# A change to a kernel

A Trainium2 kernel in raw Bass. Each change is traced through the code before it is run; then its result is given, and at the end why.

## The inputs

From the reference program:

~~~python
D_MODEL = 1024
BATCH = 1
SEQ = 512
DEPTH = 2
D_FF = 2816
MLSTM_HEADS = 4
MLSTM_HEAD_DIM = 64
MLSTM_WIDTH = MLSTM_HEADS * MLSTM_HEAD_DIM
MLSTM_CHUNK = 64
SSM_HEADS = 8
SSM_HEAD_DIM = 64
SSM_WIDTH = SSM_HEADS * SSM_HEAD_DIM
SSM_STATE = 128
SSM_GROUPS = 2
SSM_CONV = 4
SSM_CONV_DIM = SSM_WIDTH + 2 * SSM_GROUPS * SSM_STATE
SSM_CHUNK = 128
DIFF_HEADS = 4
DIFF_QK_DIM = 32
DIFF_V_DIM = 64
DIFF_WIDTH = DIFF_HEADS * DIFF_V_DIM
Q_BLOCK = 128
REL_BUCKETS = 32
REL_MAX_DIST = 128
D_MIX = MLSTM_WIDTH + SSM_WIDTH + DIFF_WIDTH
IN_SPLIT_SIZES = (MLSTM_WIDTH, MLSTM_WIDTH, MLSTM_WIDTH, MLSTM_WIDTH, MLSTM_HEADS, MLSTM_HEADS,
                  SSM_WIDTH, SSM_CONV_DIM, SSM_HEADS,
                  2 * DIFF_HEADS * DIFF_QK_DIM, 2 * DIFF_HEADS * DIFF_QK_DIM, DIFF_WIDTH)
D_IN = sum(IN_SPLIT_SIZES)
NORM_EPS = 1e-6
DEPTH_2 = 1
GRID_W = 64
CTX_LEN = 256
MIX_WIDTH = D_MODEL
DN_WIDTH = MIX_WIDTH // 2
DN_HEADS = 4
DN_HEAD_DIM = DN_WIDTH // DN_HEADS
def setup_inputs(seed=0):
    out = dict(first_inputs(seed))
    for name, value in second_inputs(seed + 1).items():
        if name != "x":
            out[name + "_2"] = value
    return out
def setup_inputs(seed=0):
    import zlib
    import numpy as np
    out = dict(_drawn_inputs(seed))
    spreads = {}
    factors = {'ssm_conv_b': 5.277,
     'ctx_2': 6.973,
     'c_ctx_2': 8.0,
     'b_mod_2': 8.0,
     'norm1_2': 8.0,
     'norm2_2': 8.0,
     'a_log_2': 3.73,
     'dn_norm_2': 8.0,
     'pool_scale_2': 4.297,
     'norm_f_2': 2.827}
    for name, (base, spread) in spreads.items():
        noise = np.random.default_rng([zlib.crc32(name.encode()), seed]).standard_normal(out[name].shape)
        drawn = base * np.exp(spread * noise) if base else spread * noise
        out[name] = __import__('jax').numpy.asarray(drawn.astype(out[name].dtype))
    for name, factor in factors.items():
        out[name] = (out[name] * factor).astype(out[name].dtype)
    return out
~~~

## The kernel

This version passes the check below. Parts that the changes do not touch are left out, as marked.

~~~python
import numpy as np
import concourse.bass as bass
import concourse.mybir as mybir
from concourse.alu_op_type import AluOpType as ALU
F32 = mybir.dt.float32
FR = mybir.dt.float32r
U32 = mybir.dt.uint32
ACT = mybir.ActivationFunctionType
AX = mybir.AxisListType.X
T = 512
D = 1024
FF = 2816
# ... lines 13 to 15 left out
EPS = 1e-6
# ... lines 17 to 19 left out
def const_arrays():
# ... lines 21 to 36 left out
    oh = ((bucket[None, :] == np.arange(32)[:, None]) & (rel >= 0)[None, :]).astype(np.float32)
    neg = np.tile(np.where(rel < 0, np.float32(-BIG), np.float32(0.0)), (128, 1))
    box = np.zeros((4, 512, 512), np.float32)
    for g, w in enumerate((2, 4, 8, 16)):
# ... lines 41 to 45 left out
        R = ((np.arange(8)[None] >= lr[:, None]) & (np.arange(8)[None] < hr[:, None])) * 1.0
        C = ((np.arange(64)[None] >= lc[:, None]) & (np.arange(64)[None] < hc[:, None])) * 1.0
        cnt = ((hr - lr)[:, None] * (hc - lc)[None, :]).astype(np.float64).reshape(512)
        K = np.kron(R, C) / cnt[:, None] - np.eye(512)
# ... lines 50 to 59 left out
    out, at = {}, 0
# ... lines 61 to 67 left out
    def tick(self, key, by=1):
        self.n += by
        assert self.value.setdefault(key, self.n) == self.n, key
        return self.sem, by
    def at(self, key):
        return self.sem, (self.value.get(key, 1) if self.k.counting else self.value[key])
# ... lines 74 to 76 left out
    def tick(self, key, by=1):
        return self.count.tick((self.name, key), by)
    def at(self, key):
        return self.count.at((self.name, key))
# ... lines 81 to 83 left out
    def wait_ge(self, *points):
        for sem, v in points:
            if self.seen.get(sem.name, 0) < v:
                self.seen[sem.name] = v
                self.h.wait_ge(sem, v)
# ... lines 89 to 92 left out
    def __init__(self, k, name, slots, before=None):
        self.slots, self.count, self.released = slots, 0, {}
        self.landed = [k.count(f"{name}{i}") for i in range(len(slots))]
        self.before = before or {}
# ... lines 97 to 99 left out
    def load(self, e, n, src, w=SLOT):
# ... lines 101 to 108 left out
    def at(self, n):
        return self.landed[n % len(self.slots)].at(n)
    def slot(self, n, w=SLOT):
        return self.slots[n % len(self.slots)][:, 0:w]
def mm(e, out, l, r, start=True, stop=True):
    return e.h.matmul(out, l, r, start=start, stop=stop)
# ... lines 115 to 120 left out
def ts(e, out, a, s1, op0, s2=None, op1=None):
    if op1 is None:
        return e.h.tensor_scalar(out, a, s1, None, op0)
    return e.h.tensor_scalar(out, a, s1, s2, op0, op1)
def stt(e, out, a, s, b, op0, op1):
    return e.h.scalar_tensor_tensor(out, a, s, b, op0, op1)
def act(e, out, a, f, bias=0.0, scale=1.0, acc=None):
    if acc is not None:
        return e.h.activation(out, a, f, bias=bias, scale=scale, accum_out=acc)
    return e.h.activation(out, a, f, bias=bias, scale=scale)
def v3(ap, a):
    return ap.rearrange("p (a b) -> p a b", a=a)
# ... lines 133 to 144 left out
class Kernel:
# ... lines 146 to 150 left out
        self.bank = [nc.alloc_psum_tensor(f"ps{i}", [128, 512], F32) for i in range(8)]
        al = self.al
        self.ring = Ring(self, "w_landed", [al(SLOT) for _ in range(NSLOT)])
        self.kst = al(128 * len(CONSTS))
        self.K = {n: self.kst[:, i * 128:(i + 1) * 128] for i, n in enumerate(CONSTS)}
# ... lines 156 to 161 left out
        self.xT = v3(al(4096), 8)
        self.hTf = al(4096)
        self.hT = v3(self.hTf, 8)
        self.rstd = al(512)
# ... lines 166 to 168 left out
        self.MOD = v3(al(96), 48)
        self.A1, self.A2, self.Ac = al(8), al(8), al(8)
        self.two = [al(512), al(512)]
        self.nacc = self.rstd
# ... lines 173 to 185 left out
    def at(self, a, n, dt=F32):
        h = self.nc.alloc_sbuf_tensor_at(f"b{self.nbuf}", [128, n], dt, offset=MEM_AT + 4 * a)
        self.nbuf += 1
        self.where[h.name] = a
        return h[:, :]
    def al(self, n):
        a = self.top
        self.top += (n + 7) // 8 * 8
        assert self.top <= self.NM, (self.top, self.NM)
        return self.at(a, n)
# ... lines 196 to 202 left out
    def col(self, n, i=0, w=1):
        return self.cols[:, self.coff[n][0] + i:self.coff[n][0] + i + w]
    def row(self, n):
        return self.rows[:, self.roff[n][0]:self.roff[n][0] + self.roff[n][1]]
    def tr(self, e, out, i):
        n = i.shape[0]
        return e.h.transpose(out, i, self.K["ident"][0:n, 0:n])
# ... lines 210 to 214 left out
        self.P, self.S, self.V, self.G = (Part(k.count(f"{kind}_{n}"), name) for n in ("sums", "acts", "vecs", "pools"))
        self.ends = []
        self.two, self.nacc, self.rstd = k.two, k.nacc, k.rstd
# ... lines 218 to 225 left out
    def __init__(self, kind, n, half, src, tag, nf=8):
        self.kind, self.n, self.half, self.src, self.tag, self.nf = kind, n, half, src, tag, nf
class Dense(Stage):
    after, presplit = None, False
# ... lines 230 to 233 left out
    def add(self, kind, src, w, tag, nf=8):
# ... lines 235 to 270 left out
        hi, lo, src = self.views(i)
# ... lines 272 to 277 left out
        hi, lo, src = self.views(i)
# ... lines 279 to 282 left out
    def fm_pe(self, e, i, bank, n, src, ready, order=range(8)):
# ... lines 284 to 302 left out
    def stat_act(self, e, k, src, there):
        n = src.shape[1]
        out = self.two[k % 2] if k else self.nacc
        e.wait_ge(there)
        if k > 2:
            e.wait_ge(self.V.at(("add", k - 2)))
        act(e, out[:, 0:n], src, ACT.Square).then_inc(*self.S.tick(("sq", k)))
    def stat_dve(self, e, k, src):
        if k == 0:
            return
        acc = self.nacc[:, 0:src.shape[1]]
        e.wait_ge(self.S.at(("sq", k)), self.S.at(("sq", 0)) if k == 1 else self.V.at(("add", k - 1)))
        tt(e, acc, acc, self.two[k % 2][:, 0:src.shape[1]], ALU.add).then_inc(*self.V.tick(("add", k)))
    def norm_pe(self, e, bank, n, there):
        e.wait_ge(there)
        mm(e, bank[:, 0:n], self.k.K["one"], self.nacc[:, 0:n]).then_inc(*self.P.tick("norm"))
    def norm_dve(self, e, bank, n):
        r = self.rstd[:, 0:n]
        e.wait_ge(self.P.at("norm"))
        ts(e, r, bank[:, 0:n], 1.0 / D, ALU.mult, EPS, ALU.add).then_inc(*self.V.tick("mean"))
        e.wait_ge(self.V.at("mean"))
        e.h.reciprocal(r, r).then_inc(*self.V.tick("recip"))
# ... lines 325 to 333 left out
    def scale_dve(self, e, n, src, dst, scale_col, shift_col=None, full=None):
# ... lines 335 to 375 left out
        self.ends = [(self.V, ("add", 7))]
# ... lines 377 to 380 left out
    def act(self, e):
        k, A, after = self.k, self.k.A, self.after
        e.h.dma_start(k.cols, A["cols"]).then_inc(*self.dma["cols"].tick(0, 16))
        for i in range(4):
            e.h.dma_start(k.xT[:, 2 * i:2 * i + 2, :], v3(A["xt"], 8)[:, 2 * i:2 * i + 2, :]).then_inc(*self.dx[i].tick(0, 16))
        e.h.dma_start(k.kst, A["k_const"]).then_inc(*self.dma["k_const"].tick(0, 16))
        e.wait_ge(self.dma["cols"].at(0))
        after.pre_act(e, 0)
        after.pre_act(e, 1)
        after.split_act(e, 0)
        for c in range(2, 8):
            after.pre_act(e, c)
        after.split_act(e, 1)
        for c in range(8):
            self.stat_act(e, c, k.xT[:, c, :], self.x_there(c))
        yield
    def dve(self, e):
        k, after = self.k, self.after
# ... lines 399 to 411 left out
        al, self.host = k.al, host
        self.oh, self.rb, self.neg = al(640), al(4), al(640)
        self.F = v3(al(2560), 4)
        self.smw, self.cs, self.tmp = al(512), v3(al(256), 8), al(16)
# ... lines 416 to 418 left out
        self.ends = [(self.V, "Ac"), (self.P, ("col", 11)), (self.dma["F_out"], 0)]
# ... lines 420 to 436 left out
        k, B = self.k, self.k.bank
# ... lines 438 to 464 left out
    def act(self, e, name, i):
        k, A = self.k, self.k.A
        if name == "begin":
            for h in range(4):
                r = slice(32 * h, 32 * h + 32)
                e.h.dma_start(self.oh[r, :], A["k_oh"]).then_inc(*self.dma["k_oh"].tick(h - 3, 16))
                e.h.dma_start(self.rb[r, :], A["rel_bias"]).then_inc(*self.dma["rel_bias"].tick(h - 3, 16))
            e.h.dma_start(self.neg, A["k_neg"]).then_inc(*self.dma["k_neg"].tick(0, 16))
            e.h.dma_start(self.smw, A["smallw"]).then_inc(*self.dma["smallw"].tick(0, 16))
            e.h.dma_start(k.sel[0:4, :], A["k_sel"]).then_inc(*self.dma["k_sel"].tick(0, 16))
            e.h.dma_start(k.rows, A["rows"]).then_inc(*self.dma["rows"].tick(0, 16))
            act(e, self.tmp, k.col("c", 0, 16), ACT.Tanh, scale=0.5).then_inc(*self.S.tick("tanh"))
        elif name == "small":
            e.wait_ge(self.dma["smallw"].at(0))
            e.h.copy(k.swh, self.smw).then_inc(*self.S.tick("swh"))
        elif name == "mod" and i % 2 == 0:
            e.wait_ge(self.P.at(("load", i)))
            if i >= 4:
                e.wait_ge(self.P.at(("col", i // 2 - 2)))
            e.h.copy(self.MR[(i // 2) % 2], k.bank[4][:, :]).then_inc(*self.S.tick(("row", i)))
        elif name == "MOD":
            self.consts(e)
# ... lines 487 to 528 left out
        self.raw, self.cn, self.ctmp, self.tile0, self.dst, self.scale = raw, n, tmp, tile0, dst, scale
# ... lines 530 to 552 left out
        act(e, y, x, ACT.Tanh, scale=0.5).then_inc(*self.S.tick(("ctanh", i)))
# ... lines 554 to 574 left out
class Delta(Stage):
    SETUP = ("soft", "beta", "decay", "cum")
    NAMES = ("ex", "kk", "tr", "lev0", "lev1", "lev2", "lev3", "lev4", "lev5", "Y", "off", "wu", "wS", "state")
    def __init__(self, k, name, nt, kT, Kt, Vt, qT, ab, O, groups, parts, al, host=None):
# ... lines 579 to 593 left out
        self.B = k.bank[8 - m:]
# ... lines 595 to 597 left out
        self.ends = [(self.V, (s, j, self.last)), (self.P, (s, j, "state")), (self.S, (s, j, "wT")), (self.G, (s, j, "mask"))]
# ... lines 599 to 614 left out
    def act(self, e, *step):
        return self.act_step(e, *step) if step else self.run(e, self.act_step)
# ... lines 617 to 629 left out
    def cs(self, step, j):
        return slice(self.tile(step, j) * 128, self.tile(step, j) * 128 + 128)
    def half(self, j):
        return (0, 64) if j < 4 else (64, 0)
    def pe_step(self, e, name, r):
        k, P, S, V, G, K = self.k, self.P, self.S, self.V, self.G, self.k.K
        nt, n8 = self.nt, 8 * self.nt
        s, J = self.rounds[r]
        R = (slice(0, 64), slice(64, 128))
# ... lines 639 to 652 left out
        for j in J if name not in self.SETUP else ():
# ... lines 654 to 666 left out
            elif name == "kk":
                kh = self.kT[:, j % 4, self.cs(s, j)]
# ... lines 669 to 722 left out
        k, P, S, V = self.k, self.P, self.S, self.V
# ... lines 724 to 776 left out
    def weights_dve(self, e, r, j):
        K, s = self.k.K, self.rounds[r][0]
# ... lines 779 to 782 left out
    def dve_step(self, e, name, r):
        k, P, S, V, G, K = self.k, self.P, self.S, self.V, self.G, self.k.K
# ... lines 785 to 872 left out
        k, S, G = self.k, self.S, self.G
# ... lines 874 to 886 left out
class Context(Conv):
    def __init__(self, k, host):
        super().__init__(k, "ctx", "ctx")
        al, self.host = k.al, host
# ... lines 891 to 896 left out
        self.two, self.rstd = [al(256), al(256)], al(256)
        self.nacc = self.rstd
# ... lines 899 to 903 left out
        self.ends = [(self.V, "S0"), (self.S, ("turn", 3)), (self.P, ("turn", 3))]
# ... lines 905 to 918 left out
    def bank(self, i):
        return self.k.bank[4 + i % 2]
    def turn(self, m):
        t = m % 2
        src, dst = (self.kT, self.Kt) if m < 2 else (self.vT, self.Vt)
# ... lines 924 to 929 left out
        k, P, S, V, B = self.k, self.P, self.S, self.V, self.k.bank
# ... lines 931 to 953 left out
    def act(self, e, name, i):
        k, P, S, V, B = self.k, self.P, self.S, self.V, self.k.bank
        if name == "load":
            e.h.dma_start(self.cT, v3(k.A["ctxt"], 8)).then_inc(*self.dma.tick(0, 16))
        elif name == "stat":
            self.stat_act(e, i, self.cT[:, i, :], self.dma.at(0))
        elif name == "rstd":
            e.wait_ge(V.at("recip"))
            act(e, self.rstd, self.rstd, ACT.Sqrt).then_inc(*S.tick("rstd"))
        elif name == "scale":
            e.wait_ge(V.at(("scaled", i)))
            e.h.copy(self.hp(i)[0], self.two[i % 2]).then_inc(*S.tick(("nhi", i)))
        elif name == "item":
            self.put_act(e, i, self.bank(i), self.host.P.at(("sum", self.at_item[i])))
        elif name == "conv":
            self.conv_act(e, i)
        elif name == "finish":
            self.finish_act(e, i)
        elif name == "turn" and i % 2:
            e.wait_ge(P.at(("turn", i)))
            e.h.copy(self.turn(i)[1], B[4 + i][:, :]).then_inc(*S.tick(("turn", i)))
    def dve(self, e, name, i):
        k, P, S, V, B = self.k, self.P, self.S, self.V, self.k.bank
# ... lines 977 to 1001 left out
            e.h.tensor_copy(self.turn(i)[1], B[4 + i][:, :]).then_inc(*V.tick(("turn", i)))
# ... lines 1003 to 1008 left out
        al = k.al
# ... lines 1010 to 1031 left out
        self.ends = [(self.V, ("add", 7)), (self.P, ("sum", self.mine[-1]))]
# ... lines 1033 to 1062 left out
    def bank(self, i):
        return self.k.bank[self.place(i) % 4]
# ... lines 1065 to 1094 left out
        k, P, S, V = self.k, self.P, self.S, self.V
# ... lines 1096 to 1125 left out
    def act(self, e):
        k, P, S, V = self.k, self.P, self.S, self.V
        self.enter(e)
        for name, i in self.steps():
            if name == "guest":
                self.guest.act(e, *i)
                yield
                continue
            tag = self.items[min(i, len(self.items) - 1)].tag
            if name == "split":
                self.split_act(e, i)
            elif name == "nsplit":
                self.after.split_act(e, i)
            elif name == "norm":
                e.wait_ge(V.at("recip"))
                act(e, k.rstd, k.rstd, ACT.Sqrt).then_inc(*S.tick("rstd"))
            elif name == "read" and tag[0] == "item":
                self.guest.act(e, *tag)
            elif name == "read" and tag[0] == "up":
                f = tag[1]
                grp = self.group(f)
                t, g = k.two[f % 2], self.g[f % 2]
                e.wait_ge(V.at(("g", f)))
                if f >= 2:
                    e.wait_ge(V.at(("alo", f - 2)))
                act(e, t, g, ACT.Tanh, scale=0.5).then_inc(*S.tick(("tanh", f)))
                e.wait_ge(V.at(("both", f)))
                if grp:
                    e.wait_ge(P.at(("sum", self.index["down", grp - 1, 7])))
                e.h.copy(self.ahi[:, f - self.f0[grp], :], t).then_inc(*S.tick(("ahi", f)))
            elif name == "read" and tag[0] == "down" and tag[1] == 3:
                d = tag[2]
                if self.pre_next:
                    self.after.pre_act(e, d)
                self.stat_act(e, d, k.xT[:, d, :], V.at(tag))
            yield
    def dve(self, e):
        k, P, S, V = self.k, self.P, self.S, self.V
# ... lines 1164 to 1205 left out
class Mixer(Dense):
# ... lines 1207 to 1209 left out
        al = k.al
# ... lines 1211 to 1241 left out
        self.order = self.EARLY + self.LATE
# ... lines 1243 to 1261 left out
        self.ends = [(self.V, ("add", 7)), (self.P, ("sum", len(self.items) - 1))]
# ... lines 1263 to 1345 left out
    def bank(self, i):
        if i >= self.np:
            return 4 + (i - self.np) % 4
        return 4 + self.nth(i) % 2
# ... lines 1350 to 1363 left out
    def pe(self, e):
        k, P, S, V, K, B = self.k, self.P, self.S, self.V, self.k.K, self.k.bank
        self.enter(e)
        for name, i in self.steps():
# ... lines 1368 to 1410 left out
            elif name == "mA":
                h, r0 = i, (i % 2) * 64
                qh, kh = self.qk[r0:r0 + 64, h // 2, :], self.qk[r0:r0 + 64, 2 + h // 2, :]
# ... lines 1414 to 1488 left out
        k, P, S, V, B = self.k, self.P, self.S, self.V, self.k.bank
# ... lines 1490 to 1520 left out
        P, S, V, B = self.P, self.S, self.V, self.k.bank
# ... lines 1522 to 1538 left out
        P, S, V, B = self.P, self.S, self.V, self.k.bank
# ... lines 1540 to 1567 left out
        k, P, S, V, B = self.k, self.P, self.S, self.V, self.k.bank
# ... lines 1569 to 1700 left out
    def dve(self, e):
        k, P, S, V, K, B = self.k, self.P, self.S, self.V, self.k.K, self.k.bank
        self.enter(e)
        for name, i in self.steps():
# ... lines 1705 to 1798 left out
            elif name == "sA":
# ... lines 1800 to 1811 left out
                for s in range(4):
# ... lines 1813 to 1816 left out
                    stt(e, E, E, self.dts[:, s, h:h + 1], self.CB[:, s, s * 128:512], ALU.mult, ALU.mult).then_inc(
# ... lines 1818 to 1828 left out
            elif name == "snorm" and i == 4:
                ms = self.sms
                e.wait_ge(S.at(("ssq", 3, 1)))
                ts(e, ms, ms, 1.0 / 256, ALU.mult, EPS, ALU.add).then_inc(*V.tick("smean"))
                e.wait_ge(V.at("smean"))
                e.h.reciprocal(ms, ms).then_inc(*V.tick("srec"))
# ... lines 1835 to 1841 left out
            elif name == "turn":
                e.wait_ge(P.at(("turn", i)), S.at(("yhi", i)))
# ... lines 1844 to 1846 left out
    def rms_dve(self, e, i, Y, ms, wrow, which, there):
        V, S, l = self.V, self.S, self.l
        ms = v3(ms, 4)
# ... lines 1850 to 1854 left out
        elif i == 4:
            e.wait_ge(V.at((which, "sq", 3)))
            e.h.tensor_reduce(ms, sq, AX, ALU.add).then_inc(*V.tick((which, "sum")))
            e.wait_ge(V.at((which, "sum")))
            ts(e, ms, ms, 1.0 / 64, ALU.mult, EPS, ALU.add).then_inc(*V.tick((which, "mean")))
            e.wait_ge(V.at((which, "mean")))
            e.h.reciprocal(ms, ms).then_inc(*V.tick("mrec" if which == "m" else "drec2"))
        else:
# ... lines 1863 to 1865 left out
            tt(e, y(t), y(t), bc, ALU.mult).then_inc(*V.tick((which, "scaled", t)))
            e.wait_ge(V.at((which, "scaled", t)))
# ... lines 1868 to 1874 left out
    def conv_dve(self, e, i, n):
        k, S, V = self.k, self.S, self.V
# ... lines 1877 to 1881 left out
        ts(e, a, o[:, 0:512], k.cols[:, w:w + 1], ALU.mult, k.col(f"cb_{self.l}", n), ALU.add).then_inc(
            *V.tick(("conv", n, 0)))
        for j in range(1, 4):
            e.wait_ge(V.at(("conv", n, j - 1)))
            stt(e, a, o[:, j:j + 512], k.cols[:, w + j:w + j + 1], a, ALU.mult, ALU.add).then_inc(*V.tick(("conv", n, j)))
        if n:
            self.silu_dve(e, n - 1)
    def silu_dve(self, e, n):
        S, V = self.S, self.V
        x = self.xbc[:, n, 3:515]
        e.wait_ge(S.at(("ctanh", n)))
        ts(e, x, x, 0.5, ALU.mult, 0.5, ALU.add).then_inc(*V.tick(("csig", n)))
        e.wait_ge(V.at(("csig", n)))
        tt(e, x, self.cvt[n % 2], x, ALU.mult).then_inc(*V.tick(("xbc", n)))
    def gate_dve(self, e, name):
        k, P, S, V, B = self.k, self.P, self.S, self.V, self.k.bank
        if name == "gates":
# ... lines 1899 to 1905 left out
            ts(e, self.u1, self.e1, 1.0, ALU.add).then_inc(*V.tick("gu"))
            e.wait_ge(V.at("gu"))
            ts(e, self.d1, self.u1, -1.0, ALU.add).then_inc(*V.tick("gd"))
# ... lines 1909 to 1913 left out
            stt(e, self.Lc, self.SPx, 0.0, self.Lc, ALU.max, ALU.add).then_inc(*V.tick("soft"))
# ... lines 1915 to 1934 left out
        elif name == "mt":
# ... lines 1936 to 1945 left out
            ts(e, lam[:, 5:6], lam[:, 4:5], self.lam_init, ALU.add).then_inc(*V.tick("lam"))
class Mixer2(Conv):
    def __init__(self, k):
        super().__init__(k, "mixb", "mixb")
        al = k.al
# ... lines 1951 to 1976 left out
        self.ends = [(self.V, "O"), (self.S, ("mT", 3)), (self.P, ("pool", 3))]
# ... lines 1978 to 2013 left out
    def turn(self, m):
        t = m % 4
        src, dst = (self.kT, self.Kt) if m < 4 else (self.vT, self.Vt)
        return [src[:, i, t * 128:t * 128 + 128] for i in range(4)], dst[:, t, :]
    def pe(self, e):
        k, P, S, V, B = self.k, self.P, self.S, self.V, self.k.bank
        self.enter(e)
        for name, i in self.steps():
# ... lines 2022 to 2042 left out
            elif name == "turn":
# ... lines 2044 to 2047 left out
                if i >= 6:
                    e.wait_ge((S if i % 2 else V).at(("turn", i - 6)))
# ... lines 2050 to 2053 left out
                p.then_inc(*P.tick(("turn", i)))
            elif name == "box":
# ... lines 2056 to 2061 left out
                else:
                    e.wait_ge(S.at(("turn", 7)), V.at(("turn", 6)))
# ... lines 2064 to 2072 left out
    def act(self, e):
        k, P, S, V, B = self.k, self.P, self.S, self.V, self.k.bank
        self.enter(e)
        e.h.dma_start(self.poolw, k.A["poolw"]).then_inc(*self.dma.tick(0, 16))
        for name, i in self.steps():
            if name == "split":
                self.split_act(e, i)
            elif name == "norm":
                self.scale_act(e, 512, self.hp)
            elif name == "sum":
                it = self.items[i]
                if it.kind == "fm":
                    c = self.conv_of(i)
                    self.put_act(e, c, B[4 + c % 2], P.at(("sum", i)))
                else:
                    e.wait_ge(P.at(("sum", i)))
                    e.h.copy(self.tok_to(i), v3(B[it.half][:, :], 2)).then_inc(*S.tick(("tok", i)))
            elif name == "finish":
                self.finish_act(e, i)
            elif name == "conv":
                self.conv_act(e, i)
            elif name == "gate":
                e.wait_ge(S.at(("tok", self.last_gate - 1 + i // 2)))
                if i >= 2:
                    e.wait_ge(V.at(("gate", i - 2)))
                act(e, k.two[i % 2], self.gate[:, i, :], ACT.Tanh, scale=0.5).then_inc(*S.tick(("gtanh", i)))
            elif name == "turn" and i % 2:
                e.wait_ge(P.at(("turn", i)))
                e.h.copy(self.turn(i)[1], B[i % 6][:, :]).then_inc(*S.tick(("turn", i)))
            elif name == "box":
                e.wait_ge(P.at(("box", i)), V.at(("conv", 11, 3)))
                e.h.copy(self.mT[:, i, :], B[2 * (i % 2)][:, :]).then_inc(*S.tick(("mT", i)))
            yield
    def dve(self, e):
        k, P, S, V, B = self.k, self.P, self.S, self.V, self.k.bank
        self.enter(e)
        e.h.memset(self.raw, 0.0).then_inc(*V.tick("zero"))
        for name, i in self.steps():
            if name == "split":
                self.split_dve(e, i)
            elif name == "norm":
                self.norm_dve(e, B[7], 512)
                self.scale_dve(e, 512, k.xT, self.hp, lambda c: k.A1[:, c:c + 1], lambda c: k.MOD[:, c, 0:1])
# ... lines 2116 to 2119 left out
            elif name == "gate":
                t, g = k.two[i % 2], self.gate[:, i, :]
                e.wait_ge(S.at(("gtanh", i)))
                ts(e, t, t, 0.5, ALU.mult, 0.5, ALU.add).then_inc(*V.tick(("gsig", i)))
# ... lines 2124 to 2128 left out
            elif name == "turn" and i % 2 == 0:
                e.wait_ge(P.at(("turn", i)))
                e.h.tensor_copy(self.turn(i)[1], B[i % 6][:, :]).then_inc(*V.tick(("turn", i)))
            elif name == "box":
                e.wait_ge(P.at(("pool", i)))
                ts(e, self.poolT[:, i, :], B[2 * (i % 2) + 1][:, :], k.col("psc", i), ALU.mult).then_inc(*V.tick(("pool", i)))
# ... lines 2135 to 2138 left out
class MixerOut(Dense):
    def __init__(self, k, m):
        super().__init__(k, "outb", "outb")
        self.m, self.nt = m, 4
        self.sq, self.ms = k.hTf[:, 0:2048], k.al(16)
# ... lines 2144 to 2149 left out
        self.ends = [(self.V, ("add", 7)), (self.P, ("sum", 7))]
# ... lines 2151 to 2156 left out
    def pe(self, e):
        k, P, S, V, B = self.k, self.P, self.S, self.V, self.k.bank
        self.enter(e)
        for c in range(4):
            for t in range(4):
                e.wait_ge(V.at(("O", t)))
                p = k.tr(e, B[c][:, t * 128:t * 128 + 128], self.m.O[:, t, c * 128:c * 128 + 128])
            p.then_inc(*P.tick(("turn", c)))
        for i in range(8):
            if i >= 2:
                e.wait_ge(V.at(("x", i - 2)))
            self.fm_pe(e, i, B[4 + i % 2], 512, self.op, lambda c: V.at(("ylo", c)))
        yield
    def act(self, e):
        k, P, S, V, B = self.k, self.P, self.S, self.V, self.k.bank
        self.enter(e)
        for c in range(16):
            act(e, self.sq[:, 128 * c:128 * c + 128], self.piece(c), ACT.Square, acc=self.ms[:, c:c + 1]).then_inc(
                *S.tick(("ssq", c)))
        e.wait_ge(V.at("recip"))
        act(e, self.ms, self.ms, ACT.Sqrt).then_inc(*S.tick("rstd"))
        self.split_act(e, 0)
        e.wait_ge(S.at(("ssq", 15)))
        for c in range(4):
            e.wait_ge(P.at(("turn", c)))
            e.h.copy(self.op(c)[0], B[c][:, :]).then_inc(*S.tick(("yhi", c)))
        for c in range(4):
            e.h.copy(self.op(4 + c)[0], self.m.poolT[:, c, :]).then_inc(*S.tick(("yhi", 4 + c)))
        self.split_act(e, 1)
        for i in range(8):
            if i + 2 < 8:
                self.split_act(e, i + 2)
            self.stat_act(e, i, k.xT[:, i, :], V.at(("x", i)))
        yield
    def dve(self, e):
        k, P, S, V, B, ms = self.k, self.P, self.S, self.V, self.k.bank, self.ms
        self.enter(e)
        e.wait_ge(S.at(("ssq", 15)))
        ts(e, ms, ms, 1.0 / 128, ALU.mult, EPS, ALU.add).then_inc(*V.tick("mean"))
        e.wait_ge(V.at("mean"))
        e.h.reciprocal(ms, ms).then_inc(*V.tick("recip"))
        e.wait_ge(S.at("rstd"))
        for t in range(4):
            for c in range(4 * t, 4 * t + 4):
                stt(e, self.piece(c), self.piece(c), ms[:, c:c + 1], k.row("dn"), ALU.mult, ALU.mult).then_inc(
# ... lines 2202 to 2205 left out
        for c in range(8):
            e.wait_ge(S.at(("yhi", c)))
            src = B[c][:, :] if c < 4 else self.m.poolT[:, c - 4, :]
            tt(e, self.op(c)[1], src, self.op(c)[0].bitcast(F32), ALU.subtract).then_inc(*V.tick(("ylo", c)))
        self.split_dve(e, 1)
        for i in range(8):
            if i + 2 < 8:
                self.split_dve(e, i + 2)
            e.wait_ge(P.at(("sum", i)))
            x = k.xT[:, i, :]
            stt(e, x, B[4 + i % 2][:, :], k.MOD[:, 16 + i, 0:1], x, ALU.mult, ALU.add).then_inc(*V.tick(("x", i)))
            self.stat_dve(e, i, x)
        yield
class Experts(Dense):
    def __init__(self, k, m):
        super().__init__(k, "exp", "exp")
        al = k.al
        spare = k.top
        k.reset(k.where[k.units.tensor.name])
        hh, hl = al(4096), al(4096)
        self.hp = k.parts(hh, hl)
# ... lines 2227 to 2232 left out
        self.yhi, self.ylo = k.fr(yef[:, 0:1024]), k.fr(yef[:, 1024:2048])
        assert k.top <= k.where[m.utf.tensor.name]
        k.reset(spare)
        self.oh = [k.fr(al(512)) for _ in range(2)]
        self.slots = [k.b4f, k.low[:, 0:SLOT], k.low[:, SLOT:2 * SLOT], m.utf, m.rawf[:, 0:SLOT]] + k.ring.slots + [
            k.hTf[:, 0:SLOT], k.hTf[:, SLOT:2 * SLOT]]
        self.idx, self.ixT = k.memu[:, 0:64], k.memu[:, 64:72]
        piece = lambda i: (hh, hl)[i // 4][:, (i % 4) * 1024:(i % 4) * 1024 + 1024]
# ... lines 2241 to 2251 stand in the diff
        k = self.k
        for i in range(5):
            self.ring.before[i] = self.delta.ends
        for i in range(4):
            old = [n for n in range(k.ring.count - 4, k.ring.count) if n % 4 == i][0]
            self.ring.before[5 + i] = k.ring.released.get(old, ())
        self.ring.before[9] = self.ring.before[10] = [(self.P, ("ht", 7))]
        for pr in range(8):
            for m, (w, half) in enumerate(self.wides()):
                for kh in range(2):
# ... lines 2262 to 2269 stand in the diff
            for c in range(4):
                kk = kh * 4 + c
                for x in range(2):
                    p = mm(e, bank[64 * x:64 * x + 64, :], src[:, kk, 64 * x:64 * x + 64], w[x][:, c, :], kk == 0, kk == 7)
            p.then_inc(*self.P.tick(("w", pr, m, kh)))
            for x in range(2):
                self.ring.released[n + x] = [(self.P, ("w", pr, m, kh))]
    def tr_pe(self, e, name, pr, h, src):
        for c in range(4):
            kk = 4 * h + c
            p = self.k.tr(e, self.k.bank[6 + h][:, c * 128:c * 128 + 128], src[:, kk * 128:kk * 128 + 128])
        p.then_inc(*self.P.tick((name, pr, h)))
    def xT_pe(self, e, pr):
        e.wait_ge(self.gat[pr].at(0))
        for h in range(2):
            if pr:
                e.wait_ge((self.S if h else self.V).at(("hidT", pr - 1, h)))
# ... lines 2287 to 2303 stand in the diff
        self.norm_pe(e, B[7], 512, self.before.V.at(("add", 7)))
        self.small_pe(e, B[0], 3, 512, self.hp)
        self.small_tr_pe(e, B[1], 4)
        for m in range(8):
            i, k0 = m // 2, 4 * (m % 2)
            if m >= 4:
                e.wait_ge(S.at(("ht", m - 4)))
            for c in range(4):
                p = k.tr(e, B[3 + m % 4][:, c * 128:c * 128 + 128], k.hT[:, k0 + c, i * 128:i * 128 + 128])
            p.then_inc(*P.tick(("ht", m)))
        e.wait_ge(V.at("aff"))
        for t in range(4):
            p = k.tr(e, B[2][0:16, t * 128:t * 128 + 128], self.lg[:, t, :])
# ... lines 2317 to 2319 left out
        for pr in range(8):
            x = pr % 2
            e.wait_ge(V.at(("xT", pr, 0)), S.at(("xT", pr, 1)))
            for m in range(4):
# ... lines 2324 to 2331 stand in the diff
                    e.wait_ge(V.at(("y", pr - 1, 6 + h)))
                else:
                    e.wait_ge((S if h else V).at(("xT", 0, h)))
                self.tr_pe(e, "hidT", pr, h, self.hid[x])
# ... lines 2336 to 2344 stand in the diff
        e.h.copy(self.xeT[pr % 2][:, 4:8, :], v3(self.k.bank[7][:, :], 4)).then_inc(*self.S.tick(("xT", pr, 1)))
    def act(self, e):
        k, P, S, V, B = self.k, self.P, self.S, self.V, self.k.bank
        self.enter(e)
        self.scale_act(e, 512, self.hp, k.hT)
        e.wait_ge(V.at("logits"))
        act(e, self.lg, self.lg, ACT.Exp).then_inc(*S.tick("exp"))
        for m in range(8):
            i, k0 = m // 2, 4 * (m % 2)
            e.wait_ge(P.at(("ht", m)))
            e.h.copy(self.ht[:, i, k0 * 128:k0 * 128 + 512], B[3 + m % 4][:, :]).then_inc(*S.tick(("ht", m)))
# ... lines 2356 to 2367 left out
        for pr in range(8):
            x = pr % 2
            for h in range(2):
                e.wait_ge(P.at(("w", pr, 2 * h, 1)))
                if pr:
                    e.wait_ge(V.at(("hid", pr - 1, h)))
                act(e, self.ex[h], B[2 * h][:, :], ACT.Tanh, scale=0.5).then_inc(*S.tick(("tanh", pr, h)))
            e.wait_ge(P.at(("hidT", pr, 1)))
            e.h.copy(self.hidT[x][:, 4:8, :], v3(B[7][:, :], 4)).then_inc(*S.tick(("hidT", pr, 1)))
            if pr < 7:
                self.xT_act(e, pr + 1)
            e.wait_ge(V.at("vT"))
            for h in range(2):
                e.wait_ge(P.at(("w", pr, 4 + h, 1)))
                if pr:
# ... lines 2383 to 2390 stand in the diff
        if pr >= 2:
            e.wait_ge(P.at(("y", pr - 2, 7)))
# ... lines 2393 to 2406 stand in the diff
        self.norm_dve(e, B[7], 512)
        self.scale_dve(e, 512, k.xT, self.hp, lambda c: k.A2[:, c:c + 1], lambda c: k.MOD[:, 24 + c, 0:1], k.hT)
        self.small_dve(e, B[0], 512)
        self.small_tr_dve(e, B[1], 4, lg)
# ... lines 2411 to 2416 left out
        e.h.tensor_reduce(mx[:, :, 0], lg, AX, ALU.add).then_inc(*V.tick("sum"))
        e.wait_ge(V.at("sum"))
        e.h.reciprocal(mx, mx).then_inc(*V.tick("rsum"))
# ... lines 2420 to 2433 left out
        e.h.tensor_copy(self.ixf, self.ixT).then_inc(*V.tick("ixf"))
        e.wait_ge(V.at("ixf"), self.G.at("iota"))
        self.xT_dve(e, 0)
        e.wait_ge(self.dma["valT"].at(0))
# ... lines 2438 to 2451 stand in the diff
                self.xT_dve(e, pr + 1)
            for h in range(2):
                cs = slice(h * 512, h * 512 + 512)
# ... lines 2455 to 2461 stand in the diff
        self.enter(e)
        e.h.iota(self.iot, [[1, 512]], base=0, channel_multiplier=0, allow_small_or_imprecise_dtypes=True).then_inc(
            *G.tick("iota"))
        e.wait_ge(self.dma["h"].at(0), self.dma["idxT"].at(0))
        for pr in range(8):
            x = pr % 2
            if pr >= 2:
                e.wait_ge(P.at(("xT", pr - 2, 1)))
# ... lines 2470 to 2472 left out
        yield
class Output(Dense):
    def __init__(self, k):
# ... lines 2476 to 2522 stand in the diff
    first = FFN(k, 0, "n1_0", Modulation)
    stages = [Begin(k), first, Mixer(k, 0), FFN(k, 1, "n2_0", Context)]
    c = stages[-1].guest
# ... lines 2526 to 2536 left out
    for a, b in zip(stages, stages[1:]):
        b.before = a
# ... lines 2539 to 2578 left out
def lay_out(i):
# ... lines 2580 to 2628 left out
    cols["normf"] = c8(f(i["norm_f_2"]))
# ... lines 2630 to 2655 left out
~~~

## The check

Each version is built for the chip and then run in the instruction-level simulator with its race detector on. The run must end, and the outputs must be finite and agree with the reference within bounds. A version can fail by a data race, a semaphore race, a deadlock, NaN or inf, wrong values, a read of memory that it has not written, or a refusal by the build. The simulator fills memory that was never written with NaN and refuses most reads of bytes that still belong to an earlier tile.

## Change 1, to the kernel above

~~~diff
--- before.py
+++ after.py
@@ -2241,11 +2241,12 @@
         self.xe = [piece(0), piece(1)]
         self.xeT = [v3(piece(2), 8), v3(piece(3), 8)]
         self.hid = [piece(4), piece(5)]
+        self.fin = v3(hh, 8)
         self.hidT = [v3(piece(6), 8), v3(piece(7), 8)]
         self.dma = {n: k.count(f"d_{n}") for n in ("h", "idx", "val", "idxT", "valT")}
         self.gat = [k.count(f"gather{i}") for i in range(8)]
         self.ring = Ring(k, "e_landed", self.slots)
-        self.ends = [(self.V, ("add", 7)), (self.P, ("y", 7, 7))]
+        self.ends = [(self.V, ("y", 7, 7)), (self.P, ("y", 7, 7)), (self.S, ("ye", 7, 1))]
     def wides(self):
         return [("eg", 0), ("eu", 0), ("eg", 1), ("eu", 1), ("ed", 0), ("ed", 1)]
     def sp(self, e):
@@ -2262,8 +2263,8 @@
                     for x in range(2):
                         self.ring.load(e, 24 * pr + 4 * m + 2 * kh + x, k.A[w][(2 * pr + x) * 4 + half * 2 + kh])
         yield
-    def wide_pe(self, e, pr, m, bank, src):
-        for kh in range(2):
+    def wide_pe(self, e, pr, m, bank, src, halves=(0, 1)):
+        for kh in halves:
             n = 24 * pr + 4 * m + 2 * kh
             w = [v3(self.ring.slot(n + x), 4) for x in range(2)]
             e.wait_ge(self.ring.at(n), self.ring.at(n + 1))
@@ -2287,17 +2288,22 @@
             else:
                 e.wait_ge(self.S.at(("ht", 7)))
             self.tr_pe(e, "xT", pr, h, self.xe[pr % 2])
-    def y_pe(self, e, pr):
-        k, P, S, V = self.k, self.P, self.S, self.V
-        e.wait_ge(V.at(("ye", pr, 1)), V.at(("oh", pr)))
-        for c in range(8):
-            if c >= 4:
+    def ybank(self, pr, c):
+        return self.k.bank[c if pr == 7 else 4 + c % 4]
+    def y_pe(self, e, pr, cs=range(8)):
+        P, S, V = self.P, self.S, self.V
+        for c in cs:
+            e.wait_ge(V.at(("ye", pr, c // 4 if pr == 7 else 1)), V.at(("oh", pr)))
+            if pr == 7:
+                e.wait_ge(V.at(("hid", 7, c // 2)) if c < 4 else S.at(("ye", 7, c - 4)) if c < 6 else
+                          (S if c == 7 else V).at(("hidT", 7, c - 6)))
+            elif c >= 4:
                 e.wait_ge(V.at(("y", pr, c - 4)))
-            elif c >= 2 and pr < 7:
+            elif c >= 2:
                 e.wait_ge((S if c == 3 else V).at(("xT", pr + 1, c - 2)))
-            b, cs = k.bank[4 + c % 4], slice(c * 128, c * 128 + 128)
-            mm(e, b[:, :], self.yhi[:, cs], self.oh[pr % 2], True, False)
-            mm(e, b[:, :], self.ylo[:, cs], self.oh[pr % 2], False, True).then_inc(*P.tick(("y", pr, c)))
+            b, f = self.ybank(pr, c), slice(c * 128, c * 128 + 128)
+            mm(e, b[:, :], self.yhi[:, f], self.oh[pr % 2], True, False)
+            mm(e, b[:, :], self.ylo[:, f], self.oh[pr % 2], False, True).then_inc(*P.tick(("y", pr, c)))
     def pe(self, e):
         k, P, S, V, B = self.k, self.P, self.S, self.V, self.k.bank
         self.enter(e)
@@ -2324,8 +2330,8 @@
                 if pr:
                     e.wait_ge(V.at(("hid", pr - 1, m // 2)))
                 self.wide_pe(e, pr, m, B[m], self.xeT[x])
-            if pr:
-                self.y_pe(e, pr - 1)
+                if pr and m == 0:
+                    self.y_pe(e, pr - 1)
             for h in range(2):
                 e.wait_ge(V.at(("hid", pr, h)))
                 if pr:
@@ -2336,9 +2342,13 @@
             if pr < 7:
                 self.xT_pe(e, pr + 1)
             e.wait_ge(V.at(("hidT", pr, 0)), S.at(("hidT", pr, 1)))
-            for h in range(2):
-                self.wide_pe(e, pr, 4 + h, B[4 + h], self.hidT[x])
-        self.y_pe(e, 7)
+            self.wide_pe(e, pr, 4, B[4], self.hidT[x])
+            if pr < 7:
+                self.wide_pe(e, pr, 5, B[5], self.hidT[x])
+        self.wide_pe(e, 7, 5, B[5], self.hidT[1], (0,))
+        self.y_pe(e, 7, range(4))
+        self.wide_pe(e, 7, 5, B[5], self.hidT[1], (1,))
+        self.y_pe(e, 7, range(4, 8))
         yield
     def xT_act(self, e, pr):
         e.wait_ge(self.P.at(("xT", pr, 1)))
@@ -2383,8 +2393,10 @@
                     e.wait_ge(P.at(("y", pr - 1, 7)))
                 act(e, self.yhi[:, h * 512:h * 512 + 512], B[4 + h][:, :], ACT.Copy, scale=self.vT[:, pr:pr + 1]).then_inc(
                     *S.tick(("ye", pr, h)))
-        for c in range(8):
-            self.stat_act(e, c, k.xT[:, c, :], V.at(("y", 7, c)))
+                for c in range(4 * h, 4 * h + 4) if pr == 7 else ():
+                    x_ = k.xT[:, c, :]
+                    self.stat_act(e, c, x_, V.at(("y", 7, c)))
+                    act(e, self.fin[:, c, :], x_, ACT.Copy, scale=k.col("normf", c)).then_inc(*S.tick(("fin", c)))
         yield
     def xT_dve(self, e, pr):
         P, V = self.P, self.V
@@ -2393,14 +2405,16 @@
         ts(e, self.oh[pr % 2], self.iot, self.ixf[:, pr:pr + 1], ALU.is_equal).then_inc(*V.tick(("oh", pr)))
         e.wait_ge(P.at(("xT", pr, 0)))
         e.h.tensor_copy(self.xeT[pr % 2][:, 0:4, :], v3(self.k.bank[6][:, :], 4)).then_inc(*V.tick(("xT", pr, 0)))
-    def y_dve(self, e, pr):
+    def y_dve(self, e, pr, cs=range(8)):
         k = self.k
-        for c in range(8):
+        for c in cs:
             e.wait_ge(self.P.at(("y", pr, c)))
             y = k.xT[:, c, :]
-            stt(e, y, k.bank[4 + c % 4][:, :], k.MOD[:, 40 + c, 0:1], y, ALU.mult, ALU.add).then_inc(*self.V.tick(("y", pr, c)))
-            if pr == 7:
-                self.stat_dve(e, c, y)
+            stt(e, y, self.ybank(pr, c)[:, :], k.MOD[:, 40 + c, 0:1], y, ALU.mult, ALU.add).then_inc(*self.V.tick(("y", pr, c)))
+            if pr == 7 and c % 4:
+                self.stat_dve(e, c - 1, k.xT[:, c - 1, :])
+        if pr == 7:
+            self.stat_dve(e, cs[-1], k.xT[:, cs[-1], :])
     def dve(self, e):
         k, P, S, V, B, lg, mx = self.k, self.P, self.S, self.V, self.k.bank, self.lg, self.mx
         self.enter(e)
@@ -2438,14 +2452,14 @@
         ts(e, self.vT, self.vT, 0.5, ALU.mult).then_inc(*V.tick("vT"))
         for pr in range(8):
             x = pr % 2
+            if pr:
+                self.y_dve(e, pr - 1)
             for h in range(2):
                 e.wait_ge(S.at(("tanh", pr, h)))
                 t = self.ex[h]
                 stt(e, t, t, 1.0, B[2 * h][:, :], ALU.add, ALU.mult).then_inc(*V.tick(("silu", pr, h)))
                 e.wait_ge(V.at(("silu", pr, h)), P.at(("w", pr, 2 * h + 1, 1)))
                 tt(e, self.hid[x][:, h * 512:h * 512 + 512], t, B[2 * h + 1][:, :], ALU.mult).then_inc(*V.tick(("hid", pr, h)))
-            if pr:
-                self.y_dve(e, pr - 1)
             e.wait_ge(P.at(("hidT", pr, 0)))
             e.h.tensor_copy(self.hidT[x][:, 0:4, :], v3(B[6][:, :], 4)).then_inc(*V.tick(("hidT", pr, 0)))
             if pr < 7:
@@ -2455,7 +2469,8 @@
                 e.wait_ge(S.at(("ye", pr, h)), V.at("vT"))
                 stt(e, self.ylo[:, cs], B[4 + h][:, :], self.vT[:, pr:pr + 1], self.yhi[:, cs].bitcast(F32), ALU.mult,
                     ALU.subtract).then_inc(*V.tick(("ye", pr, h)))
-        self.y_dve(e, 7)
+                if pr == 7:
+                    self.y_dve(e, 7, range(4 * h, 4 * h + 4))
         yield
     def pool(self, e):
         k, P, V, G = self.k, self.P, self.V, self.G
@@ -2476,47 +2491,55 @@
         super().__init__(k, "out", "out")
         k.reset()
         self.ot = [k.al(1024) for _ in range(4)]
+        self.ms, self.warm = k.al(8)[:, 0:4], k.al(8)[:, 0:1]
         self.dma = [k.count(f"out_x{i}") for i in range(4)]
+        self.order = [(i, h) for h in range(2) for i in range(4)]
     def sp(self, e):
         for c in self.dma:
             e.wait_ge(c.at(0))
         yield
+    def bank(self, i, h):
+        return self.k.bank[4 * h + i]
     def pe(self, e):
-        k, P, S, V, B = self.k, self.P, self.S, self.V, self.k.bank
+        k, P, V, x = self.k, self.P, self.V, self.before
         self.enter(e)
-        self.norm_pe(e, B[7], 512, self.before.V.at(("add", 7)))
-        for m in range(8):
-            i, k0 = m // 2, 4 * (m % 2)
-            if m >= 6:
-                e.wait_ge((S if m % 2 else V).at(("ot", m - 6)))
+        for i, h in self.order:
+            if (i, h) == (3, 1):
+                b = k.bank[7]
+                e.wait_ge(x.V.at(("add", 7)))
+                for t in range(4):
+                    p = mm(e, b[:, t:t + 1], k.nacc[:, t * 128:t * 128 + 128], k.K["one"][:, 0:1])
+                p.then_inc(*P.tick("sum"))
+                e.wait_ge(V.at("mean"))
             for c in range(4):
-                e.wait_ge(V.at(("scaled", k0 + c)))
-                p = k.tr(e, B[m % 6][:, c * 128:c * 128 + 128], k.hT[:, k0 + c, i * 128:i * 128 + 128])
-            p.then_inc(*P.tick(("ot", m)))
+                e.wait_ge(x.S.at(("fin", 4 * h + c)))
+                p = k.tr(e, self.bank(i, h)[:, c * 128:c * 128 + 128], x.fin[:, 4 * h + c, i * 128:i * 128 + 128])
+            p.then_inc(*P.tick(("turn", i, h)))
         yield
     def act(self, e):
-        k, P, S, V, B = self.k, self.P, self.S, self.V, self.k.bank
-        r = k.rstd
+        k, P, S, V = self.k, self.P, self.S, self.V
         self.enter(e)
+        act(e, self.warm, k.K["one"][:, 0:1], ACT.Sqrt)
         e.wait_ge(V.at("recip"))
-        act(e, r, r, ACT.Sqrt).then_inc(*S.tick("rstd"))
+        act(e, self.ms, self.ms, ACT.Sqrt).then_inc(*S.tick("rstd"))
+        e.wait_ge(S.at("rstd"))
         for i in range(4):
-            e.wait_ge(P.at(("ot", 2 * i + 1)))
-            e.h.copy(self.ot[i][:, 512:1024], B[(2 * i + 1) % 6][:, :]).then_inc(*S.tick(("ot", 2 * i + 1)))
-            e.wait_ge(V.at(("ot", 2 * i)), S.at(("ot", 2 * i + 1)))
+            e.wait_ge(P.at(("turn", i, 0)))
+            act(e, self.ot[i][:, 0:512], self.bank(i, 0)[:, :], ACT.Copy, scale=self.ms[:, i:i + 1]).then_inc(*S.tick(("ot", i)))
+            e.wait_ge(V.at(("ot", i)), S.at(("ot", i)))
             e.h.dma_start(k.out_x[i * 128:(i + 1) * 128, :], self.ot[i]).then_inc(*self.dma[i].tick(0, 16))
         yield
     def dve(self, e):
-        k, P, S, V, B = self.k, self.P, self.S, self.V, self.k.bank
+        k, P, S, V = self.k, self.P, self.S, self.V
         self.enter(e)
-        self.norm_dve(e, B[7], 512)
+        e.wait_ge(P.at("sum"))
+        ts(e, self.ms, k.bank[7][:, 0:4], 1.0 / D, ALU.mult, EPS, ALU.add).then_inc(*V.tick("mean"))
+        e.wait_ge(V.at("mean"))
+        e.h.reciprocal(self.ms, self.ms).then_inc(*V.tick("recip"))
         e.wait_ge(S.at("rstd"))
-        for c in range(8):
-            stt(e, k.hT[:, c, :], k.xT[:, c, :], k.col("normf", c), k.rstd, ALU.mult, ALU.mult).then_inc(
-                *V.tick(("scaled", c)))
         for i in range(4):
-            e.wait_ge(P.at(("ot", 2 * i)))
-            e.h.tensor_copy(self.ot[i][:, 0:512], B[(2 * i) % 6][:, :]).then_inc(*V.tick(("ot", 2 * i)))
+            e.wait_ge(P.at(("turn", i, 1)))
+            ts(e, self.ot[i][:, 512:1024], self.bank(i, 1)[:, :], self.ms[:, i:i + 1], ALU.mult).then_inc(*V.tick(("ot", i)))
         yield
 def build(nc, A, out_x):
     k = Kernel(nc, A, out_x)
~~~

### Trace

1. The diff, hunk by hunk.
- `Experts.__init__`: adds `fin = v3(hh, 8)`, which shares bytes with `xe` and `xeT`; `ends` becomes V y(7,7), P y(7,7), S ye(7,1).
- `wide_pe`: gains `halves`.
- `y_pe` and `ybank`: for pr=7 the banks become 0..7, with new waits.
- `pe`: y_pe(pr-1) moves behind m=0; the tail splits m=5 of pair 7 around y_pe(7, 0..3).
- `act`: squares and `fin` are made per half for pr=7.
- `y_dve` and `dve`: `y_dve` takes a range, stats run one chunk late, and the call moves to the loop top.
- `Output`: transposes the unscaled `fin` into 8 banks, gets token sums as `[128,4]` in bank 7, and scales rows during evacuation; new `ms`, `warm`, `order`.

2. Moved y_pe, pr=1. PE runs wide m=0 into B0, then y_pe(0): c=0,1 use B4,B5 after `V.at(("ye", 0, 1))`. DVE's ye waits S ye, so both readers of B4 and B5 are done. c=2,3 use B6,B7 after V xT(1,0) and S xT(1,1), already waited for at the loop top. c=4..7 wait V y(0,0..3). DVE's first act in pr=1 is `self.y_dve(e, pr - 1)`, which needs only P y. Is there a cycle? PE needs DVE's y, DVE needs PE's y for the same c only, and neither needs silu(1) or hid(1). None forms. Then m=1..3 proceed, needing hid(0,...).

3. Buffers around it, pr=3. hidT(3,h) into B6+h waits V y(2,6+h). Wide 4,5 into B4,B5 come after V y(2,6), behind y(2,4) and y(2,5) on DVE. yhi is rewritten after P y(2,7). DVE writes `ylo` after S ye(3,h), hence later still. `oh[x]` is rewritten in `xT_dve` after P y(pr-2,7). All of these stay ordered.

4. Tail on PE: wide(7,4), wide(7,5,(0,)), y 0..3, wide(7,5,(1,)), y 4..7. Does the open group in B5 lose its written bits? The Trainium skill's PSUM page says a first matmul clears bits of its own bank only. y 0..3 start in B0..B3, so B5's bits remain and kk=4..7 accumulate. Ring indices n=188,189 then 190,191 keep their order; P ticks follow program order.

5. Banks of y_pe(7). c=0,1 wait V hid(7,0), the last reader of B0 and B1; the tanh read of B0 precedes silu through S tanh. c=2,3 wait hid(7,1). c=4: S ye(7,0) and V ye(7,1) cover ACT and DVE reads of B4. c=5: S ye(7,1), V ye(7,1). c=6: V hidT(7,0); c=7: S hidT(7,1). Data: c=0..3 read columns 0..511 of yhi/ylo, written by ye(7,0); c=4..7 read those of ye(7,1). ACT's half-1 write touches columns 512 and up only, disjoint from the reads of y 0..3.

6. Can the tail deadlock? ACT: ye(7,0); sq 0, fin 0, up to fin 3; then P w(7,5,1); ye(7,1). DVE: ye(7,0); y0; y1, stat 0 (returns); y2, add1; y3, add2; add3; then ye(7,1).
sq3 waits V y(7,3) and add1; add1 waits sq1 and sq0; add3 waits sq3. PE's y 0..3 need only ye(7,0), hid and oh(7), so they flow; PE's second half of m=5 waits on no stat. Then ye(7,1), y4; y5, add4; y6, add5; y7, add6; add7. sq6 needs add4, issued after y5; sq7 needs add5, issued after y6. No cycle.
`two[k%2]`: sq4 overwrites two[0] after add2; sq5 overwrites two[1] after add3. Correct.

7. `fin` against `xe`/`xeT`. `hh` has 4096 columns: c=0..3 cover pieces 0,1 (xe), c=4..7 pieces 2,3 (xeT). fin(0) is written after V y(7,0), which follows P y(7,0), itself behind PE's transposes of xe[1] and all matmuls on xeT[1] (m=0..3 of pair 7). The last gather was waited for by `xT_pe(7)`. So the old contents are dead. `fin` reads xT after `stat_act` waited V y(7,c), and its scale `k.col("normf", c)` is the column the old Output used; ACT waited on the `cols` DMA in Begin. ACT Copy with a `[128,1]` scale is a legal form.

8. Output PE. Turn (0,0), c=0 waits fin(0), behind V y(7,0), the reader of B0; turns (1..3,0) follow fin(3), so B1..B3 are drained. Banks 4..6 come after fin(7), behind V y(7,7). Before (3,1): `x.V.at(("add", 7))`, four N=1 matmuls into B7 columns 0..3. Each start clears bits, not data, and nothing accumulates, so four columns survive. Then V mean is waited for before B7 is overwritten, and mean is the only reader. out[p,t] = sum over features of nacc[:, t*128+p], so `ms[:, t]` is the token's sum on the partition where the transpose puts that token. Operands are F32 SBUF and PSUM.

9. Output ACT/DVE. mean waits P sum; recip waits mean; Sqrt waits recip; both engines wait S rstd before using `ms` as a scalar. The skill warns that same-engine use of a fresh scalar needs a semaphore; `e.wait_ge(S.at("rstd"))` is there on ACT. ot[i] columns 0..511 from bank i by ACT, 512..1023 from bank 4+i by DVE; DMA waits both. Concurrent reads are of different banks. x*normf*rstd equals the old product. `warm` is written but never read, from `K["one"]`, loaded at start; it needs no increment.

10. Dropping add 7 from `ends`: does any Output access depend on it? `nacc` is read only after the explicit wait. `ms` is written after P sum. Closed.

11. Does `ot`, `ms` or `warm` overlap `fin`? Previously the Experts regions were dead in Output; now `hh` is live until turn (3,1). `hh` starts at `k.where[k.units...]`; `ot` starts where `k.reset()` leaves the top. The size of `units` and the reset base are left out. ot[0] can be written by ACT after rstd, when PE has passed V mean and may still be reading fin 4..7 in turn (3,1). `ms` is written at mean, when turns (0..2,1) are complete but (3,1) is pending. If the ranges met, this would be a race; the printed lines do not show that they meet. `units` is a kernel-wide attribute that Experts goes back to, with `spare` saved, so it plausibly lies below the stage base. How far below cannot be formed. This remains open.

12. Weighing. Ordering, banks, accumulation, stats and arithmetic all close. The riskiest new access is the read of `x.fin` in Output beside `ot` writes. Its order against the producer closes with `e.wait_ge(x.S.at(("fin", 4 * h + c)))`, while its placement rests on omitted lines. No fault follows from the printed lines, so the forecast is a pass, with a race through that overlap as the main alternative.

Verdict before the run: it passes the check (chance of passing: 77 in 100).

### Result

The version passed the check. It also gave the right result on a Trainium2 chip.

## Why change 1 passed

A near version failed with a data race:

~~~text
PsumBankConflict: PSUM bank conflict (core 0): PE WRITE(ps5) and the earlier DVE READ(ps5) both use PSUM bank 5, partitions 0-31, and nothing orders them: the earlier instruction is DVE instruction #3132 and engine PE is only synchronized with DVE instructions through #3131.
[cut]
~~~

From that version to this one:

~~~diff
--- before.py
+++ after.py
@@ -2294,5 +2294,5 @@
         P, S, V = self.P, self.S, self.V
         for c in cs:
-            e.wait_ge(V.at(("ye", pr, c // 4)), V.at(("oh", pr)))
+            e.wait_ge(V.at(("ye", pr, c // 4 if pr == 7 else 1)), V.at(("oh", pr)))
             if pr == 7:
                 e.wait_ge(V.at(("hid", 7, c // 2)) if c < 4 else S.at(("ye", 7, c - 4)) if c < 6 else
~~~

The weakest place is `y_pe` for pairs before the last. There c=1 writes `self.k.bank[c if pr == 7 else 4 + c % 4]`, bank 5. DVE reads that bank in `stt(e, self.ylo[:, cs], B[4 + h][:, :], ...)` with h=1, which ticks `("ye", pr, 1)`.

For c=0 and c=1 of these pairs, no other branch of `y_pe` adds a wait. The index `c // 4 if pr == 7 else 1` makes PE wait for half 1 before either write. The near version used `c // 4` for every pair, so c=1 waited only for half 0. Its message has PE writing ps5 while synchronized through DVE #3131, with the reader at #3132. That fits two neighbouring `ye` instructions; the exact pair is likely, since the message names no source line.

In pair 7, half 0 suffices for c=0..3: they write banks 0..3, guarded by `V.at(("hid", 7, c // 2))`, and read only columns 0..511. Banks 4 and 5 come at c=4 and c=5, which wait for ye half 1.

The rule, from the message and the Trainium skill's page on PSUM: two engines may not touch one bank and quadrant unordered. The near version was not run on a chip; this version gave the right result on one.

The trace in hindsight. The forecast was right. Step 2 decided it: it put c=1 in B5 behind `V.at(("ye", 0, 1))`; step 5 did the same for pair 7.

In step 2, "for the same c only" holds for DVE's waits; PE's c=4..7 wait for DVE's `c - 4`, as that step also says, and no cycle forms. Step 8 is false in "Banks 4..6 come after fin(7)": turn (0,1) starts bank 4 after fin(4), which follows DVE's y(7,4) read of that bank; banks 5 and 6 do follow fin(7).

Step 11 rested on left-out lines for the placement of `ot` and `ms` beside `fin`; the simulator found no race there.

To carry over. When a consumer's wait is split by data half, check each write's bank as well as its data: in the pairs where c=1 writes bank 5, it must still wait for the half-1 reader of that bank.
